# A change to a kernel

A Trainium2 kernel in Tile. Each change is traced through the code before it is run; then its result is given, and at the end why.

## The inputs

From the reference program:

~~~python
D_MODEL = 1024
BATCH = 1
SEQ = 1024
DEPTH = 2
N_MIXERS = 2
PLE_DIM = 256
CONV_DIM = D_MODEL
CONV_WIDTH = 31
HEAD_DIM = 64
HEADS_PER_GROUP = 8
DILATION_GROUPS = ((128, 1), (512, 4), (2048, 16))
N_GROUPS = len(DILATION_GROUPS)
QKV_DIM = N_GROUPS * HEADS_PER_GROUP * HEAD_DIM
ATTN_OUT_DIM = HEADS_PER_GROUP * HEAD_DIM
BLOCK = 128
ROPE_THETA = 500000.0
ROT_DIM = HEAD_DIM // 4
EPS = 1e-6
NEG_INF = -1e30
N_CONV_LAYERS = (DEPTH + 1) // 2
N_ATTN_LAYERS = DEPTH // 2
OUT_SCALE = (2.0 * DEPTH) ** -0.5
PLE_SCALE = 0.5
DEPTH_2 = 1
GRID_W = 64
NA_HEADS = 8
NA_HEAD_DIM = 64
NA_WIDTH = NA_HEADS * NA_HEAD_DIM
NA_ROWS = 8
NA_COLS = 16
RET_HEADS = 4
RET_QK_DIM = 64
RET_V_DIM = 2 * RET_QK_DIM
RET_QK_WIDTH = RET_HEADS * RET_QK_DIM
RET_V_WIDTH = RET_HEADS * RET_V_DIM
RET_CHUNK = 128
ROPE_BASE = 10000.0
MIX_WIDTH = NA_WIDTH + RET_V_WIDTH
IN_WIDTH = 3 * NA_WIDTH + 2 * RET_QK_WIDTH + 2 * RET_V_WIDTH
D_FF = 4 * D_MODEL
NEG = -1e30
F32 = jnp.float32
def setup_inputs(seed=0):
    out = dict(first_inputs(seed))
    for name, value in second_inputs(seed + 1).items():
        if name != "x":
            out[name + "_2"] = value
    return out
def setup_inputs(seed=0):
    import zlib
    import numpy as np
    out = dict(_drawn_inputs(seed))
    spreads = {}
    factors = {'norm_g': 8.0,
     'conv_dw_b': 6.37,
     'conv_ln_g': 8.0,
     'conv_ln_b': 8.0,
     'attn_q_norm': 8.0,
     'attn_k_norm': 8.0,
     'ple_norm_g': 64.0,
     'na_rpb_2': 200.0,
     'ret_norm_gain_2': 51.17,
     'norm_mix_2': 10.303,
     'norm_mlp_2': 51.744,
     'norm_final_2': 19.182}
    for name, (base, spread) in spreads.items():
        noise = np.random.default_rng([zlib.crc32(name.encode()), seed]).standard_normal(out[name].shape)
        drawn = base * np.exp(spread * noise) if base else spread * noise
        out[name] = __import__('jax').numpy.asarray(drawn.astype(out[name].dtype))
    for name, factor in factors.items():
        out[name] = (out[name] * factor).astype(out[name].dtype)
    return out
~~~

## The kernel

This version passes the check below. Parts that the changes do not touch are left out, as marked.

~~~python
import math
from contextlib import ExitStack
import numpy as np
import concourse.bass as bass
import concourse.tile as tile
from concourse import mybir
from concourse.masks import make_identity
F32 = mybir.dt.float32
FR = mybir.dt.float32r
BF = mybir.dt.bfloat16
I32 = mybir.dt.int32
AF = mybir.ActivationFunctionType
ALU = mybir.AluOpType
AX = mybir.AxisListType
PSUM = bass.MemoryType.PSUM
P = 128
S = 1024
D = 1024
KT = D // P
NT = S // P
EPS = 1e-6
NEG = -1e30
TAPS = 31
PAD = TAPS - 1
POOL_TAPS = 11
W_SIZE = 1024
W_PAIRS = 5
V_LG, V_LB, V_DB, N_VEC = range(4)
G_N0, G_P0, G_N1, G_P1, G_MIX, G_MLP, G_FIN = range(7)
class Kern:
    def __init__(self, tc, A):
        self.tc, self.nc, self.A = tc, tc.nc, A
        self.uid = 0
        self.dma_rr = 0
    def nm(self, s):
        self.uid += 1
        return f"{s}_{self.uid}"
    def pool(self, ctx, name, side=None, space=None, bufs=1):
        kw = dict(name=name, bufs=bufs, reuse_waits="tile")
        if side is not None:
            kw["side"] = side
        if space is not None:
            kw["space"] = space
        return ctx.enter_context(self.tc.tile_pool(**kw))
    def t(self, pool, shape, dt, tag, bufs=1):
        return pool.tile(shape, dt, tag=tag, name=self.nm(tag), bufs=bufs)
    def split(self, hi, lo, src, hi_eng="act", lo_eng="dve"):
        nc = self.nc
        if hi_eng == "act":
            nc.scalar.activation(hi, src, AF.Copy)
        elif hi_eng == "dve":
            nc.vector.tensor_copy(hi, src)
        else:
            nc.gpsimd.tensor_copy(hi, src)
        eng = nc.vector if lo_eng == "dve" else nc.gpsimd
        eng.tensor_tensor(out=lo, in0=src, in1=hi.bitcast(F32), op=ALU.subtract)
    def mm(self, *shape):
        return self.t(self.psm, list(shape) or [P, 512], F32, "mm", 2)
    def tr(self, *shape):
        return self.t(self.psm, list(shape) or [P, 4, P], F32, "tr", 2)
    def split_ps(self, hi, lo, src, scale=1.0):
        self.nc.scalar.activation(hi, src, AF.Copy, scale=scale)
        if scale == 1.0:
            self.nc.vector.tensor_tensor(out=lo, in0=src, in1=hi.bitcast(F32), op=ALU.subtract)
        else:
            self.nc.vector.scalar_tensor_tensor(out=lo, in0=src, scalar=scale, in1=hi.bitcast(F32),
                                                op0=ALU.mult, op1=ALU.subtract)
    def wpieces(self, src, kt, n, hi_eng="act", lo_eng="dve"):
        nc = self.nc
        per = W_SIZE // n
        got = []
        for k0 in range(0, kt, per):
            kk = min(per, kt - k0)
            st = self.t(self.wpool, [P, W_SIZE], F32, "ws", 2)
            nc.sync.dma_start(st[:, : kk * n], src[:, k0 * n : (k0 + kk) * n])
            pool, bufs = self.wpool, W_PAIRS
            if self.w_turn >= W_PAIRS:
                pool, bufs = self.wmore, self.n_more
            self.w_turn = (self.w_turn + 1) % (W_PAIRS + self.n_more)
            hi = self.t(pool, [P, W_SIZE], FR, "wh", bufs)
            lo = self.t(pool, [P, W_SIZE], FR, "wl", bufs)
            self.split(hi[:, : kk * n], lo[:, : kk * n], st[:, : kk * n], hi_eng, lo_eng)
            for k in range(kk):
                got.append((hi[:, k * n : (k + 1) * n], lo[:, k * n : (k + 1) * n]))
        return got
    def mm3(self, out, stat, mov, first, last):
        nc = self.nc
        (sh, sl), (mh, ml) = stat, mov
        nc.tensor.matmul(out, sh, mh, start=first, stop=False)
        nc.tensor.matmul(out, sh, ml, start=False, stop=False)
        nc.tensor.matmul(out, sl, mh, start=False, stop=last)
    def more_weights(self, ctx, n):
        self.n_more, self.w_turn = n, 0
        self.wmore = self.pool(ctx, self.nm("wmore"), side="left") if n else None
    def rstd(self, pool, ssq, n, width, tag="rstd"):
        nc = self.nc
        r = self.t(pool, [P, n], F32, tag, 4)
        nc.gpsimd.tensor_scalar(out=r, in0=ssq, scalar1=1.0 / width, scalar2=EPS, op0=ALU.mult, op1=ALU.add)
        nc.gpsimd.tensor_tensor(out=r, in0=r, in1=self.mhalf[:, :n], op=ALU.pow)
        return r
    def gain(self, pool, n, bufs=2):
        g = self.t(pool, [P, D], F32, "gain", bufs)
        self.nc.scalar.dma_start(g, self.A["gains"][n : n + 1, :].to_broadcast([P, D]))
        return g
    def normed(self, pool, x, gain, junk=None, bufs=2):
        nc = self.nc
        junk = self.t(*(junk or (pool, [P, D], BF, "junk", 1)))
        ssq = self.t(pool, [P, 1], F32, "ssq", 4)
        nc.scalar.activation(junk, x, AF.Square, accum_out=ssq)
        r = self.rstd(pool, ssq, 1, D, "rx")
        h = self.t(pool, [P, D], F32, "h", bufs)
        nc.vector.scalar_tensor_tensor(out=h, in0=x, scalar=r, in1=gain, op0=ALU.mult, op1=ALU.mult)
        return h
    def turn(self, h, hi, lo):
        nc = self.nc
        kt = h.shape[1] // P
        for k0 in range(0, kt, 4):
            kk = min(4, kt - k0)
            pt = self.tr()
            for k in range(kk):
                nc.tensor.transpose(pt[:, k, :], h[:, (k0 + k) * P : (k0 + k + 1) * P], self.ident)
            self.split_ps(hi(k0, kk), lo(k0, kk), pt[:, :kk, :])
    def full_dst(self, T, i):
        def g(k, kk):
            return T[:, k, i * P : (i + 1) * P] if kk == 1 else T[:, k : k + kk, i * P : (i + 1) * P]
        return g
    def tile_dst(self, T):
        def g(k, kk):
            return T[:, k, :] if kk == 1 else T[:, k : k + kk, :]
        return g
    def newH(self):
        return (self.t(self.hpool, [P, KT, S], FR, "Hh"), self.t(self.hpool, [P, KT, S], FR, "Hl"))
    def norm_into(self, pool, x, H, i, gain, junk=None):
        h = self.normed(pool, x, gain, junk)
        self.turn(h, self.full_dst(H[0], i), self.full_dst(H[1], i))
    def setup(self, ctx):
        nc, A = self.nc, self.A
# ... lines 138 to 145 left out
        self.psm = self.pool(ctx, "psm", space=PSUM)
        self.mhalf = self.t(c, [P, 16], F32, "mhalf")
        nc.gpsimd.memset(self.mhalf, -0.5)
def ple_proj(K, l, pp, pl):
    nc, A = K.nc, K.A
    w = [K.wpieces(A["ple_w_proj"][l, n], 2, 512) for n in range(2)]
    for i in range(NT):
        pi = K.t(pl, [P, 256], F32, "p", 2)
        nc.sync.dma_start(pi, A["p"][l, i * P : (i + 1) * P, :])
        ph = K.t(pl, [P, 2, P], FR, "ph", 2)
        pq = K.t(pl, [P, 2, P], FR, "pq", 2)
        K.turn(pi, K.tile_dst(ph), K.tile_dst(pq))
        for n in range(2):
            out = K.mm()
            for k in range(2):
                K.mm3(out, (ph[:, k, :], pq[:, k, :]), w[n][k], k == 0, k == 1)
            o = K.t(pl, [P, 512], F32, "sig", 3)
            nc.scalar.activation(o, out, AF.Copy)
            nc.sync.dma_start(pp[l][i * P : (i + 1) * P, n * 512 : (n + 1) * 512], o)
def layer0_segment(K, x_in, x1, x2, pp, zt, sg):
    with ExitStack() as ctx:
        K.more_weights(ctx, 3)
        pl = K.pool(ctx, "l0", side="right")
        ps = K.pool(ctx, "ps0", space=PSUM)
        conv_part(K, x_in, zt, sg, pp, pl, ps)
        return conv_out_part(K, x_in, zt, sg, pp, x1, x2, pl, ps)
def conv_part(K, x_in, zt, sg, pp, pl, ps):
    nc, A = K.nc, K.A
    H = K.newH()
    gn = K.gain(pl, G_N0)
    for i in range(NT):
        xi = K.t(pl, [P, D], F32, "x", 3)
        (nc.sync if i % 2 else nc.scalar).dma_start(xi, x_in[i * P : (i + 1) * P, :])
        K.norm_into(pl, xi, H, i, gn)
    dw = K.t(pl, [P, 8 * TAPS], F32, "dw")
    nc.scalar.dma_start(dw, A["dw"])
    def chan_gemm(w, n):
        out = K.mm()
        for k in range(KT):
            c = slice(n * 512, (n + 1) * 512)
            K.mm3(out, w[k], (H[0][:, k, c], H[1][:, k, c]), k == 0, k == KT - 1)
        return out
    ys = {}
    def ab(m):
        wb = K.wpieces(A["conv_w_in"][8 + m], KT, P)
        wa = K.wpieces(A["conv_w_in"][m], KT, P)
        y = K.t(pl, [P, PAD + S], F32, "y", 4)
        ys[m] = y
        nc.gpsimd.memset(y[:, :PAD], 0.0)
        for n in range(2):
            pb = chan_gemm(wb, n)
            sb = K.t(pl, [P, 512], F32, "sig", 3)
            nc.scalar.activation(sb, pb, AF.Sigmoid)
            pa = chan_gemm(wa, n)
            nc.vector.tensor_tensor(out=y[:, PAD + n * 512 : PAD + (n + 1) * 512], in0=pa, in1=sb, op=ALU.mult)
    def conv(m):
        y = ys.pop(m)
        acc = K.t(ps, [P, S], F32, "acc", 2)
        zp = K.t(pl, [P, S], F32, "pp", 2)
        nv = TAPS - POOL_TAPS
        for j in range(nv, TAPS):
            wj = dw[:, m * TAPS + j : m * TAPS + j + 1]
            if j == nv:
                nc.scalar.activation(zp, y[:, j : j + S], AF.Copy, scale=wj)
            else:
                tmp = K.t(pl, [P, S], F32, "x", 3)
                nc.scalar.activation(tmp, y[:, j : j + S], AF.Copy, scale=wj)
                nc.gpsimd.tensor_tensor(out=zp, in0=zp, in1=tmp, op=ALU.add)
        for j in range(nv):
            wj = dw[:, m * TAPS + j : m * TAPS + j + 1]
            if j == 0:
                nc.vector.tensor_scalar(out=acc, in0=y[:, j : j + S], scalar1=wj,
                                        scalar2=K.vec[:, V_DB * 8 + m : V_DB * 8 + m + 1],
                                        op0=ALU.mult, op1=ALU.add)
            else:
                nc.vector.scalar_tensor_tensor(out=acc, in0=y[:, j : j + S], scalar=wj, in1=acc,
                                               op0=ALU.mult, op1=ALU.add)
        nc.vector.tensor_tensor(out=zp, in0=acc, in1=zp, op=ALU.add)
        nc.sync.dma_start(zt[m], zp)
    def gate(m):
        w = K.wpieces(A["conv_w_in"][16 + m], KT, P)
        for n in range(2):
            pg = chan_gemm(w, n)
            g = K.t(pl, [P, 512], F32, "sig", 3)
            nc.scalar.activation(g, pg, AF.Silu)
            nc.sync.dma_start(sg[m][:, n * 512 : (n + 1) * 512], g)
    todo = [(ab, m) for m in range(8)] + [(gate, m) for m in range(8)] + [(lambda l: ple_proj(K, l, pp, pl), 0)]
    lead = {0: 3, 1: 4, 2: 5, 3: 7, 4: 9, 5: 11, 6: 13, 7: 16}
    n = 0
    for m in range(8):
        while n < lead[m]:
            todo[n][0](todo[n][1])
            n += 1
        conv(m)
    for f, a in todo[n:]:
        f(a)
class TokPhase:
    def __init__(self, K, w_src, kt, prep, done, pl, tags=("ah", "al")):
        self.K, self.w_src, self.kt, self.prep_f, self.done = K, w_src, kt, prep, done
        self.pl, self.tags = pl, tags
        self.act, self.w = {}, None
    def load(self):
        if self.w is None:
            self.w = [self.K.wpieces(self.w_src[n], self.kt, 512) for n in range(2)]
    def prep(self, i):
        K = self.K
        hi, lo = [K.t(self.pl, [P, self.kt, P], FR, t, 2 if self.tags[0] != self.tags[1] else 4) for t in self.tags]
        self.act[i] = (hi, lo, self.prep_f(i, hi, lo))
    def gemm(self, i):
        K = self.K
        self.load()
        hi, lo, more = self.act.pop(i)
        outs = []
        for n in range(2):
            out = K.mm()
            for k in range(self.kt):
                K.mm3(out, (hi[:, k, :], lo[:, k, :]), self.w[n][k], k == 0, k == self.kt - 1)
            outs.append(out)
        self.done(i, outs, more)
def run_tok(phases, ahead=2, fill=None):
    seq = [(p, i) for p in phases for i in range(NT)]
    for n in range(min(ahead, len(seq))):
        seq[n][0].prep(seq[n][1])
    if fill is not None:
        fill()
    for n, (p, i) in enumerate(seq):
        p.load()
        if n + ahead < len(seq):
            q, j = seq[n + ahead]
            q.prep(j)
        p.gemm(i)
def ple_phase(K, l, x1, x2, pp, gcol, pl, sh=None, **kw):
    nc, A = K.nc, K.A
    gp, gn = K.gain(pl, G_P0 if l == 0 else G_P1), K.gain(pl, gcol)
    junk = (sh, [P, D], BF, "h", 2) if sh else None
    def prep(i, hi, lo):
        xi = K.t(pl, [P, D], F32, "x", 3)
        nc.sync.dma_start(xi, x1[i * P : (i + 1) * P, :])
        h = K.normed(pl, xi, gp, junk)
        K.turn(h, K.tile_dst(hi), K.tile_dst(lo))
        return xi
    def done(i, outs, more):
        xi = more
        ppi = K.t(sh, [P, D], F32, "x", 2) if sh else K.t(pl, [P, D], F32, "pp", 2)
        nc.sync.dma_start(ppi, pp[l][i * P : (i + 1) * P, :])
        for n, out in enumerate(outs):
            c = slice(n * 512, (n + 1) * 512)
            s = K.t(sh or pl, [P, 512], F32, "sig", 3)
            nc.scalar.activation(s, out, AF.Sigmoid)
            nc.gpsimd.tensor_tensor(out=s, in0=s, in1=ppi[:, c], op=ALU.mult)
            nc.vector.tensor_tensor(out=xi[:, c], in0=xi[:, c], in1=s, op=ALU.add)
        nc.sync.dma_start(x2[i * P : (i + 1) * P, :], xi)
        if i == 0:
            ph.H = K.newH()
        K.norm_into(pl, xi, ph.H, i, gn, junk)
    ph = TokPhase(K, A["ple_w_gate"][l], KT, prep, done, pl, **kw)
    return ph
def residual(K, i, outs, x_old, x_new, pl, bufs=3):
    nc = K.nc
    xi = K.t(pl, [P, D], F32, "x", bufs)
    nc.sync.dma_start(xi, x_old[i * P : (i + 1) * P, :])
    for n, out in enumerate(outs):
        c = slice(n * 512, (n + 1) * 512)
        nc.vector.tensor_tensor(out=xi[:, c], in0=out, in1=xi[:, c], op=ALU.add)
    if x_new is not None:
        nc.sync.dma_start(x_new[i * P : (i + 1) * P, :], xi)
    return xi
def conv_out_part(K, x_in, zt, sg, pp, x1, x2, pl, ps):
    nc, A = K.nc, K.A
    def prep(i, hi, lo):
        z = K.t(pl, [P, KT, P], F32, "h", 2)
        g = K.t(pl, [P, KT, P], F32, "pp", 2)
        c = slice(i * P, (i + 1) * P)
        nc.sync.dma_start(z, zt.rearrange("m p t -> p m t")[:, :, c])
        nc.sync.dma_start(g, sg.rearrange("m p t -> p m t")[:, :, c])
        pt = K.t(ps, [P, KT, P], F32, "acc", 2)
        for m in range(KT):
            nc.tensor.transpose(pt[:, m, :], z[:, m, :], K.ident)
        st = K.t(pl, [P, 2, 6], F32, "st", 2)
        for n in range(2):
            nc.vector.bn_stats(st[:, n, :], pt[:, 4 * n : 4 * n + 4, :].rearrange("p a b -> p (a b)"))
        mv = K.t(pl, [P, 2], F32, "mv", 2)
        nc.vector.bn_aggr(mv, st.rearrange("p a b -> p (a b)"))
        r = K.rstd(pl, mv[:, 1:2], 1, 1.0, "rln")
        zn = K.t(pl, [P, KT, P], F32, "h", 2)
        nc.vector.tensor_scalar(out=zn, in0=pt, scalar1=mv[:, 0:1], scalar2=r,
                                op0=ALU.subtract, op1=ALU.mult)
        t = K.t(pl, [P, KT, P], F32, "x", 3)
        for k0 in range(0, KT, 4):
            pb = K.tr()
            for k in range(4):
                nc.tensor.transpose(pb[:, k, :], zn[:, k0 + k, :], K.ident)
            for k in range(4):
                m = k0 + k
                nc.scalar.activation(t[:, m, :], pb[:, k, :], AF.Silu,
                                     scale=K.vec[:, V_LG * 8 + m : V_LG * 8 + m + 1],
                                     bias=K.vec[:, V_LB * 8 + m : V_LB * 8 + m + 1])
        nc.vector.tensor_tensor(out=t, in0=t, in1=g, op=ALU.mult)
        K.split(hi, lo, t)
    def done(i, outs, more):
        residual(K, i, outs, x_in, x1, pl)
    def fill():
        ple_proj(K, 1, pp, pl)
    a = TokPhase(K, A["conv_w_out"], KT, prep, done, pl, tags=("y", "y"))
    b = ple_phase(K, 0, x1, x2, pp, G_N1, pl, tags=("y", "y"))
    run_tok([a, b], fill=fill)
    return b.H
DIL = (1, 4, 16)
ROT = 16
INV_FREQ = [float(v) for v in (np.float32(1.0) / np.power(np.float32(500000.0), np.arange(0, 16, 2, dtype=np.float32) / np.float32(16)))]
TWO_PI = 2.0 * math.pi
RND = 12582912.0
def two_pi_parts():
    a = np.float32(6.28125)
    b = np.float32(np.frombuffer((np.array([TWO_PI - float(a)], np.float32).view(np.uint32) & np.uint32(0xFFFFF000)).tobytes(), np.float32)[0])
    c = np.float32(TWO_PI - float(a) - float(b))
    return float(a), float(b), float(c)
def rope_tables(K, pl, sh):
    nc, A = K.nc, K.A
    n = 24 * 8
    pi = K.t(pl, [P, 24], I32, "posi")
    nc.sync.dma_start(pi, A["pos"])
    pf = K.t(pl, [P, 24], F32, "posf")
    nc.vector.tensor_copy(pf, pi)
    ang = K.t(sh, [P, 8, 24], F32, "sig", 3)
    for f in range(8):
        nc.vector.tensor_scalar(out=ang[:, f, :], in0=pf, scalar1=INV_FREQ[f], scalar2=None, op0=ALU.mult)
    trig = []
    pa, pb, pc = two_pi_parts()
    for which in range(2):
        shift = 0.25 if which == 0 else 0.0
        q = K.t(sh, [P, 8, 24], F32, "h", 2)
        r = K.t(pl, [P, 8, 24], F32, "trig", 2)
        nc.vector.tensor_scalar(out=q, in0=ang, scalar1=1.0 / TWO_PI, scalar2=shift, op0=ALU.mult, op1=ALU.add)
# ... lines 380 to 384 left out
        if which == 0:
            nc.vector.tensor_scalar(out=r, in0=r, scalar1=math.pi / 2, scalar2=None, op0=ALU.add)
        nc.vector.tensor_scalar(out=r, in0=r, scalar1=3.1415925, scalar2=-3.1415925, op0=ALU.min, op1=ALU.max)
        nc.scalar.activation(r, r, AF.Sin)
        trig.append(r)
    cos, sin = trig
    gn = K.t(pl, [P, 2, 64], F32, "qkg")
    nc.sync.dma_start(gn, A["qk_gain"])
    TC = K.t(pl, [P, 24, 2, 16], F32, "TC")
    TS = K.t(pl, [P, 24, 2, 16], F32, "TS")
# ... lines 395 to 404 left out
def attn_segment(K, H, y_dram, sh):
    nc, tc, A = K.nc, K.tc, K.A
# ... lines 407 to 409 left out
    with ExitStack() as ctx:
        K.more_weights(ctx, 3)
        pl = K.pool(ctx, "attn", side="right")
# ... lines 413 to 417 left out
        masks = [mask01, mask01, mask2]
        gn, TC, TS = rope_tables(K, pl, sh)
        KRh = K.t(pl, [P, 2, 4, P], FR, "KRh")
        KRl = K.t(pl, [P, 2, 4, P], FR, "KRl")
        def tokens(g, s):
            if g == 2:
                return slice(s, S, 8)
            if g == 1:
                return slice(s // 2 + 512 * (s % 2), 512 * (s % 2 + 1), 4)
            return slice(s * P, (s + 1) * P)
        def stat(g, s):
            return lambda k: (H[0][:, k, tokens(g, s)], H[1][:, k, tokens(g, s)])
        def stage_a(c, g, hh, s, w):
# ... lines 431 to 446 left out
            V = K.t(pl, [P, 4, P], FR, "V", 4)
# ... lines 448 to 467 left out
        def stage_b(c, g, hh, s, cur, prev):
# ... lines 469 to 482 left out
            if g == last[hh]:
                G = K.t(sh, [P, D], F32, "x", 2)[:, : 3 * 264].rearrange("p (n d) -> p n d", n=3)
# ... lines 485 to 490 left out
            for pr in range(2):
                pe = K.t(pl, [P, 2, 256], F32, "pe", 3)
                sps = [K.t(ps, [P, 256], F32, "s", 2) for _ in range(2)]
                for a in range(2):
                    qh, ql = cur["Q"][0][64 * a : 64 * a + 64, pr, :], cur["Q"][1][64 * a : 64 * a + 64, pr, :]
                    K.mm3(sps[a][:, :nk], (qh, ql), (kk(KRh, a, pr), kk(KRl, a, pr)), True, True)
                for a in range(2):
                    h = 2 * pr + a
                    nc.vector.tensor_tensor_reduce(out=pe[:, a, :nk], in0=sps[a][:, :nk], in1=mk, scale=-0.125, scalar=3e38,
                                                   op0=ALU.add, op1=ALU.min, accum_out=go[:, 256 + h : 257 + h])
                    nc.scalar.activation(pe[:, a, :nk], pe[:, a, :nk], AF.Exp, scale=-1.0,
                                         bias=go[:, 256 + h : 257 + h], accum_out=go[:, 260 + h : 261 + h])
                pt = K.t(ps, [P, 2, 2, P], F32, "pt", 1)
                for a in range(2):
                    for b in range(nb):
                        nc.tensor.transpose(pt[:, a, b, :], pe[:, a, b * P : (b + 1) * P], K.ident)
                Th = K.t(sh, [P, 2, 2, P], FR, "ah", 2)
                Tl = K.t(sh, [P, 2, 2, P], FR, "al", 2)
                K.split_ps(Th[:, :, :nb, :], Tl[:, :, :nb, :], pt[:, :, :nb, :])
                for a in range(2):
# ... lines 511 to 517 left out
            if g == last[hh]:
                combine(g, hh, s, G)
            else:
                nc.sync.dma_start(gdram[g, hh][tokens(g, s), :], go)
        def combine(g, hh, s, G):
            nm = G[:, :, 256:260]
            mn = K.t(pl, [P, 4], F32, "cmn", 2)
            nc.vector.tensor_reduce(out=mn, in_=nm.rearrange("p g h -> p h g"), op=ALU.min, axis=AX.X)
            e = K.t(pl, [P, 3, 4], F32, "ce", 2)
            nc.vector.tensor_tensor(out=e, in0=mn.unsqueeze(1).to_broadcast([P, 3, 4]), in1=nm, op=ALU.subtract)
# ... lines 528 to 534 left out
            for n in range(3):
                v = G[:, n, 0:256].rearrange("p (h d) -> p h d", h=4)
                nc.gpsimd.tensor_tensor(out=v, in0=v, in1=e[:, n, :].unsqueeze(2).to_broadcast([P, 4, 64]), op=ALU.mult)
            y = K.t(pl, [P, 256], F32, "y", 2)
            nc.vector.tensor_tensor(out=y, in0=G[:, 0, 0:256], in1=G[:, 1, 0:256], op=ALU.add)
            nc.vector.tensor_tensor(out=y, in0=y, in1=G[:, 2, 0:256], op=ALU.add)
            nc.sync.dma_start(y_dram[tokens(g, s), hh * 256 : (hh + 1) * 256], y)
        c = {"n": 0}
        steps = [(g, hh, s) for g, hh in passes for s in range(NT)]
        ws = {}
        def weights(g, hh):
            if (g, hh) not in ws:
                ws.clear()
                a = A["attn_w_qkv"][g * 2 + hh]
                ws[(g, hh)] = K.wpieces(a[:, : KT * 512], KT, 512), K.wpieces(a[:, KT * 512 :], KT, 256)
            return ws[(g, hh)]
        def run_a(n):
            g, hh, s = steps[n]
            r = stage_a(c, g, hh, s, weights(g, hh))
            c["n"] += 1
            return r
        done = {0: run_a(0)}
        for n, (g, hh, s) in enumerate(steps):
            if n + 1 < len(steps):
                done[n + 1] = run_a(n + 1)
            has_prev = (g == 0 and s > 0) or (g == 1 and s % 2 == 1)
            stage_b(c, g, hh, s, done[n], done[n - 1] if has_prev else None)
            done.pop(n - 1, None)
def attn_out_segment(K, H, y_dram, pp, x2, x3, x4, sh):
    nc, A = K.nc, K.A
    with ExitStack() as ctx:
        K.more_weights(ctx, 3)
        pl = K.pool(ctx, "tok1", side="right")
        wg = K.wpieces(A["attn_w_gate"], KT, 512)
        def prep(i, hi, lo):
            y = K.t(sh, [P, 512], F32, "h", 2)
            t = slice(i * P, (i + 1) * P)
            nc.sync.dma_start(y, y_dram[t, :])
            out = K.mm()
            for k in range(KT):
                K.mm3(out, (H[0][:, k, t], H[1][:, k, t]), wg[k], k == 0, k == KT - 1)
            g = K.t(sh, [P, 512], F32, "sig", 3)
            nc.scalar.activation(g, out, AF.Silu)
            nc.vector.tensor_tensor(out=y, in0=y, in1=g, op=ALU.mult)
            K.turn(y, K.tile_dst(hi), K.tile_dst(lo))
        def done(i, outs, more):
            residual(K, i, outs, x2, x3, sh, 2)
        a = TokPhase(K, A["attn_w_out"], 4, prep, done, sh)
        b = ple_phase(K, 1, x3, x4, pp, G_MIX, pl, sh)
        run_tok([a, b])
        return b.H
NA_BAND = (0, 8, 24, 32)
def decay_tables(K, pl):
    nc, A = K.nc, K.A
    z = K.t(pl, [P, 8], F32, "z")
    nc.sync.dma_start(z, A["decay"])
    cv = K.t(pl, [P, 4], F32, "cvec")
    nc.sync.dma_start(cv, A["ret_idx"])
    diff = K.t(pl, [P, 2, P], F32, "raw", 2)
    nc.sync.dma_start(diff, A["ret_diff"])
    e = K.t(pl, [P, 8], F32, "dec_e")
    nc.scalar.activation(e, z, AF.Exp)
    ts = lambda out, a, s1, s2, o0, o1: nc.vector.tensor_scalar(out=out, in0=a, scalar1=s1, scalar2=s2, op0=o0, op1=o1)
    tt = lambda out, a, b, op: nc.vector.tensor_tensor(out=out, in0=a, in1=b, op=op)
    new = lambda n: K.t(pl, [P, 8], F32, n)
    es, s, s2, a, b, m = new("es"), new("ss"), new("s2"), new("sa"), new("sb8"), new("sm")
    nc.vector.tensor_scalar(out=es, in0=e, scalar1=0.5, scalar2=None, op0=ALU.min)
    ts(a, es, -1.0, 2.0, ALU.mult, ALU.add)
    nc.vector.reciprocal(a, a)
    tt(s, es, a, ALU.mult)
    tt(s2, s, s, ALU.mult)
    nc.vector.memset(a, 1.0 / 19.0)
    for n in range(17, 0, -2):
        tt(a, a, s2, ALU.mult)
        nc.vector.tensor_scalar(out=a, in0=a, scalar1=1.0 / n, scalar2=None, op0=ALU.add)
    tt(a, a, s, ALU.mult)
    nc.vector.tensor_scalar(out=a, in0=a, scalar1=-2.0, scalar2=None, op0=ALU.mult)
    ts(b, e, -1.0, 1.0, ALU.mult, ALU.add)
    nc.vector.tensor_scalar(out=b, in0=b, scalar1=1e-30, scalar2=None, op0=ALU.max)
    nc.scalar.activation(b, b, AF.Ln)
# ... lines 615 to 619 left out
    DT = K.t(pl, [P, 4, P], F32, "DT")
# ... lines 621 to 625 left out
    nc.vector.tensor_scalar(out=DT, in0=DT, scalar1=0.125, scalar2=None, op0=ALU.mult)
    xi = K.t(pl, [P, 4, 2], F32, "xi")
    ze = K.t(pl, [P, 4, 2], F32, "ze")
    cd = K.t(pl, [P, 4], F32, "cd")
    for d in range(2):
        l = lg[:, 4 * d : 4 * d + 4]
        nc.vector.tensor_scalar(out=xi[:, :, d], in0=l, scalar1=cv[:, d : d + 1], scalar2=None, op0=ALU.mult)
        nc.vector.tensor_scalar(out=ze[:, :, d], in0=l, scalar1=cv[:, 2 + d : 3 + d], scalar2=None, op0=ALU.mult)
        nc.vector.tensor_scalar(out=cd[64 * d : 64 * d + 64, :], in0=lg[64 * d : 64 * d + 64, 4 * d : 4 * d + 4],
                                scalar1=128.0, scalar2=None, op0=ALU.mult)
    nc.scalar.activation(xi, xi, AF.Exp)
    nc.scalar.activation(ze, ze, AF.Exp)
    nc.vector.tensor_scalar(out=ze, in0=ze, scalar1=0.125, scalar2=None, op0=ALU.mult)
    nc.scalar.activation(cd, cd, AF.Exp)
    return DT, xi, ze, cd
def mix_segment(K, H, mix, sgd):
    nc, tc, A = K.nc, K.tc, K.A
    nvd = tc.dram_tile([S, 8, P], FR, name="nvd")
    nqd = tc.dram_tile([4, 2, 2, P, S], FR, name="nqd")
    with ExitStack() as ctx:
# ... lines 646 to 649 left out
        def tok_gemm(name, i):
            if name not in w:
                w[name] = K.wpieces(A[name], KT, 512)
            out = K.mm()
            t = slice(i * P, (i + 1) * P)
            for k in range(KT):
                K.mm3(out, (H[0][:, k, t], H[1][:, k, t]), w[name][k], k == 0, k == KT - 1)
            return out
        def nv(i):
            out = tok_gemm("w_in2_nv", i).rearrange("p (h d) -> p h d", h=8)
            v = K.t(ev, [P, 8, 2, 64], FR, "ev", 2)
            K.split_ps(v[:, :, 0, :], v[:, :, 1, :], out)
            nc.gpsimd.dma_start(nvd[i * P : (i + 1) * P], v.rearrange("p h x d -> p h (x d)"))
        def nqk(pr, which, n):
            name = f"nqk{pr}{which}"
# ... lines 665 to 677 left out
        def rgate(half, i):
            name = f"rg{half}"
            if name not in w:
                w[name] = K.wpieces(A["w_in2_rg"][half], KT, 256)
            out = K.mm(P, 256)
            t, c = slice(i * P, (i + 1) * P), slice(half * 256, (half + 1) * 256)
            for k in range(KT):
                K.mm3(out, (H[0][:, k, t], H[1][:, k, t]), w[name][k], k == 0, k == KT - 1)
            g = K.t(ev, [P, 256], F32, "ev", 2)
            nc.scalar.activation(g, out, AF.Copy)
            nc.sync.dma_start(sgd[t, c], g)
        nqks = [[(nqk, (pr, wh, n)) for wh in range(2) for n in range(2)] for pr in range(4)]
        rgs = [(rgate, (half, i)) for half in range(2) for i in range(NT)]
        todo = [(nv, (i,)) for i in range(NT)] + nqks[0]
        def fill(n):
            for _ in range(min(n, len(todo))):
                f, a = todo.pop(0)
                f(*a)
# ... lines 696 to 703 left out
        with ExitStack() as c2:
            neighbourhood(K, mix, nvd, nqd, plan, K.pool(c2, "na", side="right"), ps)
def retention(K, mix, tok_gemm, fill, pl, ps):
    nc, tc, A = K.nc, K.tc, K.A
    DT, xi, ze, cd = decay_tables(K, pl)
# ... lines 709 to 759 left out
    def zeros():
        z = K.t(pl, [P, 4, P], F32, "raw", 2)
        nc.gpsimd.memset(z, 0.0)
        return z
# ... lines 764 to 785 left out
        sh = K.t(pl, [P, 4, P], FR, "rsh", 2)
# ... lines 787 to 815 left out
def neighbourhood(K, mix, nvd, nqd, plan, pl, ps):
    nc, tc, A = K.nc, K.tc, K.A
    mixv = mix.rearrange("(r c) f -> r c f", c=64)
    vv = nvd.rearrange("(b r c) h e -> r c b (h e)", b=4, r=4)
    def load(pr):
        qk = []
        for which in range(2):
            t = [K.t(pl, [P, S], FR, "nqk", 8) for _ in range(2)]
            for x in range(2):
                nc.gpsimd.dma_start(t[x], nqd[pr, which, x])
            qk.append(t)
        VB = K.t(pl, [P, 4, 4, 2 * P], FR, "VB", 2)
        for cb in range(4):
            for row in range(4):
                lo = NA_BAND[cb]
                nc.gpsimd.dma_start(VB[32 * row : 32 * row + 32, cb],
                                    vv[row, lo : lo + 32, :, 2 * pr * P : 2 * (pr + 1) * P])
        return qk, VB
    def attend(pr, got):
        ((qh, ql), (kh, kl)), VB = got
        nxt = None
        for ab in range(2):
            bias = []
            for a in range(2):
                b = K.t(pl, [P, 3, 384], F32, "bias", 2)
                nc.sync.dma_start(b, A["na_bias"][2 * pr + a, :, ab])
                bias.append(b)
            for cb in range(4):
                lo = NA_BAND[cb]
                step = 4 * ab + cb
                if step in plan[pr]:
                    f, args = plan[pr][step]
                    f(*args)
                if step == 5 and pr < 3:
                    nxt = load(pr + 1)
                o = K.t(ps, [P, 2, P], F32, "o", 2)
                og = K.t(pl, [P, 2, 64], F32, "no", 2)
                for a in range(2):
                    r = slice(64 * a, 64 * a + 64)
                    qv = lambda T: T[r, (4 * ab + cb) * P : (4 * ab + cb + 1) * P]
                    kv = lambda T: T[r].rearrange("p (r c) -> p r c", c=64)[:, 4 * ab : 4 * ab + 12, lo : lo + 32]
                    sp = K.t(ps, [P, 384], F32, "s", 2)
                    K.mm3(sp, (qv(qh), qv(ql)), (kv(kh), kv(kl)), True, True)
                    pe = K.t(pl, [P, 384], F32, "npe", 3)
                    ms = K.t(pl, [P, 3], F32, "nms", 4)
                    nc.vector.tensor_tensor_reduce(out=pe, in0=sp, in1=bias[a][:, (0, 1, 1, 2)[cb], :], scale=-1.0, scalar=3e38,
                                                   op0=ALU.add, op1=ALU.min, accum_out=ms[:, 0:1])
                    nc.scalar.activation(pe, pe, AF.Exp, scale=-1.0, bias=ms[:, 0:1], accum_out=ms[:, 1:2])
                    pt = K.tr(P, 3, P)
# ... lines 865 to 868 left out
                    K.split_ps(Th, Tl, pt)
                    for b in range(3):
                        vb = VB[:, cb, ab + b, a * P : (a + 1) * P]
                        nc.tensor.matmul(o[:, a, :], Th[:, b, :], vb, start=b == 0, stop=False)
                        nc.tensor.matmul(o[:, a, 0:64], Tl[:, b, :], vb[:, 0:64], start=False, stop=b == 2)
                    rd = ms[:, 2:3]
                    nc.vector.reciprocal(rd, ms[:, 1:2])
                    nc.scalar.activation(og[:, a, :], o[:, a, 64:128], AF.Copy, scale=rd)
                    nc.vector.scalar_tensor_tensor(out=og[:, a, :], in0=o[:, a, 0:64], scalar=rd, in1=og[:, a, :],
                                                   op0=ALU.mult, op1=ALU.add)
                nc.sync.dma_start(mixv[8 * ab : 8 * ab + 8, 16 * cb : 16 * cb + 16, pr * P : (pr + 1) * P], og)
        return nxt
    got = load(0)
    for pr in range(4):
        got = attend(pr, got)
def mix_out_segment(K, mix, sgd, x4, x5):
    nc, A = K.nc, K.A
    with ExitStack() as ctx:
        K.more_weights(ctx, 3)
        pl = K.pool(ctx, "tok2", side="right")
        gm = K.gain(pl, G_MLP, 1)
        rgain = K.t(pl, [P, 512], F32, "rgain")
        nc.sync.dma_start(rgain, A["ret_gain"])
        H = K.newH()
        def prep(i, hi, lo):
            y = K.t(pl, [P, D], F32, "y", 2)
            nc.sync.dma_start(y, mix[i * P : (i + 1) * P, :])
            g = K.t(pl, [P, 512], F32, "gs", 2)
            nc.sync.dma_start(g, sgd[i * P : (i + 1) * P, :])
            nc.gpsimd.tensor_tensor(out=y[:, 512:1024], in0=y[:, 512:1024], in1=rgain, op=ALU.mult)
            nc.scalar.activation(g, g, AF.Silu)
            nc.vector.tensor_tensor(out=y[:, 512:1024], in0=y[:, 512:1024], in1=g, op=ALU.mult)
            K.turn(y, K.tile_dst(hi), K.tile_dst(lo))
        def done(i, outs, more):
            xi = residual(K, i, outs, x4, x5, pl)
            K.norm_into(pl, xi, H, i, gm)
        run_tok([TokPhase(K, A["w_out2"], KT, prep, done, pl)])
    return H
def mlp_segment(K, x5, H, out):
    nc, tc, A = K.nc, K.tc, K.A
    with ExitStack() as ctx:
        K.more_weights(ctx, 1)
        pl = K.pool(ctx, "mlp", side="right")
        ps = K.pool(ctx, "ps6", space=PSUM)
        xs = []
        for i in range(NT):
            xi = K.t(pl, [P, D], F32, "xres", NT)
            nc.sync.dma_start(xi, x5[i * P : (i + 1) * P, :])
            xs.append(xi)
        gf = K.gain(pl, G_FIN, 1)
        NF = 4096 // P
        def up(f):
            w = K.wpieces(A["w_up"][f], KT, P)
            uh = K.t(pl, [P, S], FR, "uh", 4)
            ul = K.t(pl, [P, S], FR, "ul", 4)
            for n in range(2):
                c = slice(n * 512, (n + 1) * 512)
                o = K.mm()
                for k in range(KT):
                    K.mm3(o, w[k], (H[0][:, k, c], H[1][:, k, c]), k == 0, k == KT - 1)
                r = K.t(pl, [P, 512], F32, "relu", 2)
                nc.scalar.activation(r, o, AF.Relu)
                nc.vector.tensor_tensor(out=r, in0=o, in1=r, op=ALU.mult)
                K.split(uh[:, c], ul[:, c], r)
            return uh, ul
        def down(us, f0):
            ws = [K.wpieces(A["w_down"][f0 + j], 1, D)[0] for j in range(len(us))]
            for i in range(NT):
                for n in range(2):
                    c = slice(n * 512, (n + 1) * 512)
                    o = K.t(ps, [P, 512], F32, "acc", 4)
                    for j, (uh, ul) in enumerate(us):
                        t = slice(i * P, (i + 1) * P)
                        K.mm3(o, (uh[:, t], ul[:, t]), (ws[j][0][:, c], ws[j][1][:, c]), j == 0, j == len(us) - 1)
                    nc.vector.tensor_tensor(out=xs[i][:, c], in0=o, in1=xs[i][:, c], op=ALU.add)
        us = [up(0), up(1)]
        for f in range(0, NF, 2):
            nxt = [up(f + 2), up(f + 3)] if f + 2 < NF else None
            down(us, f)
            us = nxt
        for i in range(NT):
            junk = K.t(pl, [P, D], BF, "junk", 1)
            ssq = K.t(pl, [P, 1], F32, "ssq", 4)
            nc.scalar.activation(junk, xs[i], AF.Square, accum_out=ssq)
            r = K.rstd(pl, ssq, 1, D, "rx")
            nc.vector.scalar_tensor_tensor(out=xs[i], in0=xs[i], scalar=r, in1=gf, op0=ALU.mult, op1=ALU.mult)
            nc.sync.dma_start(out[i * P : (i + 1) * P, :], xs[i])
def dump(K, src, out):
    with ExitStack() as c2:
        pl = K.pool(c2, "dump", side="right")
        for i in range(NT):
            o = K.t(pl, [P, D], F32, "o", 2)
            K.nc.sync.dma_start(o[:, :src.shape[1]], src[i * P : (i + 1) * P, :])
            K.nc.sync.dma_start(out[i * P : (i + 1) * P, :src.shape[1]], o[:, :src.shape[1]])
def first_norm(K, x, gcol):
    H = K.newH()
    with ExitStack() as c:
        pl = K.pool(c, "norm", side="right")
        gcol = K.gain(pl, gcol)
        for i in range(NT):
            xi = K.t(pl, [P, D], F32, "x", 2)
            K.nc.scalar.dma_start(xi, x[i * P : (i + 1) * P, :])
            K.norm_into(pl, xi, H, i, gcol)
    return H
def program(tc, A, out, upto=99, start=0):
    K = Kern(tc, A)
    def dram(name, shape):
        return tc.dram_tile(shape, F32, name=name)
    with ExitStack() as ctx:
        K.setup(ctx)
        x0 = A["x"]
        pp = [dram(f"pp{l}", [S, D]) for l in range(2)]
        x1, x2, x3, x4 = [dram(f"x{j}", [S, D]) for j in range(1, 5)]
        y = dram("y", [S, 512])
        if start == 0:
            zt, sg = dram("zt", [KT, P, S]), dram("sg", [KT, P, S])
            H1 = layer0_segment(K, x0, x1, x2, pp, zt, sg)
            if upto == 0:
                return dump(K, x2, out)
        if start == 1:
            H1 = first_norm(K, x0, G_N1)
        if start <= 1:
            with ExitStack() as c2:
                sh = K.pool(c2, "both", side="right")
                attn_segment(K, H1, y, sh)
                if upto == 1:
                    return dump(K, y, out)
                H2 = attn_out_segment(K, H1, y, pp, x2, x3, x4, sh)
        if start == 2:
            H2 = first_norm(K, x0, G_MIX)
            x4 = x0
        mix, sgd = dram("mix", [S, D]), dram("sgd", [S, 512])
        if start <= 2:
            mix_segment(K, H2, mix, sgd)
            if upto == 2:
                return dump(K, mix, out)
            x5 = dram("x5", [S, D])
            H3 = mix_out_segment(K, mix, sgd, x4, x5)
        else:
            H3 = first_norm(K, x0, G_MLP)
            x5 = x0
        mlp_segment(K, x5, H3, out)
def chunked(w, n):
    k, m = w.shape
    return np.ascontiguousarray(
        w.reshape(k // P, P, m // n, n).transpose(2, 1, 0, 3).reshape(m // n, P, (k // P) * n))
def cols(v):
    return np.asarray(v).reshape(8, P).T
def token_order(g, s):
    p = np.arange(P)
    if g == 0:
        return P * s + p
    if g == 1:
        return s // 2 + 4 * (P * (s % 2) + p)
    return s + 8 * p
# ... lines 1024 to 1077 left out
    tiles = []
# ... lines 1079 to 1090 left out
def kernel(**inputs):
    import concourse.bacc as bacc
    from concourse.bass_utils import run_bass_kernel_spmd
    arrays = {"in_" + k: v for k, v in host(inputs).items()}
    nc = bacc.Bacc("TRN2", target_bir_lowering=False, num_devices=1)
    A = {n[3:]: nc.dram_tensor(n, a.shape, mybir.dt.from_np(a.dtype), kind="ExternalInput").ap()
         for n, a in arrays.items()}
    out = nc.dram_tensor("out", (S, D), F32, kind="ExternalOutput").ap()
    with tile.TileContext(nc, schedule_with_timeline_sim=True) as tc:
        program(tc, A, out)
    r = run_bass_kernel_spmd(nc, [arrays], core_ids=[0])
    return r.results[0]["out"].reshape(1, S, D)
~~~

## The check

Each version is built for the chip and then run in the instruction-level simulator with its race detector on. The run must end, and the outputs must be finite and agree with the reference within bounds. A version can fail by a data race, a semaphore race, a deadlock, NaN or inf, wrong values, a read of memory that it has not written, or a refusal by the build. The simulator fills memory that was never written with NaN and refuses most reads of bytes that still belong to an earlier tile. Tile gives a tile its slot at its first write; tiles of one tag take their slots in the order in which the code first writes them, while other ready work may be reordered; a deadlock over slots is found when the kernel is built.

## Change 1, to the kernel above

~~~diff
--- before.py
+++ after.py
@@ -251,29 +251,43 @@
         K = self.K
         hi, lo = [K.t(self.pl, [P, self.kt, P], FR, t, 2 if self.tags[0] != self.tags[1] else 4) for t in self.tags]
         self.act[i] = (hi, lo, self.prep_f(i, hi, lo))
-    def gemm(self, i):
+    def gemm(self, i, n):
         K = self.K
         self.load()
-        hi, lo, more = self.act.pop(i)
-        outs = []
-        for n in range(2):
-            out = K.mm()
-            for k in range(self.kt):
-                K.mm3(out, (hi[:, k, :], lo[:, k, :]), self.w[n][k], k == 0, k == self.kt - 1)
-            outs.append(out)
-        self.done(i, outs, more)
-def run_tok(phases, ahead=2, fill=None):
+        hi, lo, more = self.act[i]
+        out = K.mm()
+        for k in range(self.kt):
+            K.mm3(out, (hi[:, k, :], lo[:, k, :]), self.w[n][k], k == 0, k == self.kt - 1)
+        if n == 1:
+            self.act.pop(i)
+        self.done(i, n, out, more)
+def run_tok(phases, fill=None):
     seq = [(p, i) for p in phases for i in range(NT)]
-    for n in range(min(ahead, len(seq))):
-        seq[n][0].prep(seq[n][1])
+    ready = 0
+    def prep(upto):
+        nonlocal ready
+        while ready < min(len(seq), upto):
+            q, j = seq[ready]
+            q.prep(j)
+            ready += 1
+    prep(2)
     if fill is not None:
         fill()
-    for n, (p, i) in enumerate(seq):
-        p.load()
-        if n + ahead < len(seq):
-            q, j = seq[n + ahead]
-            q.prep(j)
-        p.gemm(i)
+    for m, (p, i) in enumerate(seq):
+        if i == 0:
+            p.load()
+        if i in (0, NT - 2):
+            prep(m + 2)
+            p.gemm(i, 0)
+            p.gemm(i + 1, 0)
+            p.gemm(i, 1)
+            prep(m + 3)
+            p.gemm(i + 1, 1)
+            prep(m + 4)
+        elif i not in (1, NT - 1):
+            prep(m + 3)
+            p.gemm(i, 0)
+            p.gemm(i, 1)
 def ple_phase(K, l, x1, x2, pp, gcol, pl, sh=None, **kw):
     nc, A = K.nc, K.A
     gp, gn = K.gain(pl, G_P0 if l == 0 else G_P1), K.gain(pl, gcol)
@@ -284,32 +298,39 @@
         h = K.normed(pl, xi, gp, junk)
         K.turn(h, K.tile_dst(hi), K.tile_dst(lo))
         return xi
-    def done(i, outs, more):
-        xi = more
-        ppi = K.t(sh, [P, D], F32, "x", 2) if sh else K.t(pl, [P, D], F32, "pp", 2)
-        nc.sync.dma_start(ppi, pp[l][i * P : (i + 1) * P, :])
-        for n, out in enumerate(outs):
-            c = slice(n * 512, (n + 1) * 512)
-            s = K.t(sh or pl, [P, 512], F32, "sig", 3)
-            nc.scalar.activation(s, out, AF.Sigmoid)
-            nc.gpsimd.tensor_tensor(out=s, in0=s, in1=ppi[:, c], op=ALU.mult)
-            nc.vector.tensor_tensor(out=xi[:, c], in0=xi[:, c], in1=s, op=ALU.add)
+    def done(i, n, out, more):
+        xi, c = more, slice(n * 512, (n + 1) * 512)
+        if n == 0:
+            ppi[i] = K.t(sh, [P, D], F32, "x", 2) if sh else K.t(pl, [P, D], F32, "pp", 2)
+            nc.sync.dma_start(ppi[i], pp[l][i * P : (i + 1) * P, :])
+        s = K.t(sh or pl, [P, 512], F32, "sig", 3)
+        nc.scalar.activation(s, out, AF.Sigmoid)
+        nc.gpsimd.tensor_tensor(out=s, in0=s, in1=ppi[i][:, c], op=ALU.mult)
+        nc.vector.tensor_tensor(out=xi[:, c], in0=xi[:, c], in1=s, op=ALU.add)
+        if n == 0:
+            return
         nc.sync.dma_start(x2[i * P : (i + 1) * P, :], xi)
         if i == 0:
             ph.H = K.newH()
         K.norm_into(pl, xi, ph.H, i, gn, junk)
+    ppi = {}
     ph = TokPhase(K, A["ple_w_gate"][l], KT, prep, done, pl, **kw)
     return ph
-def residual(K, i, outs, x_old, x_new, pl, bufs=3):
-    nc = K.nc
-    xi = K.t(pl, [P, D], F32, "x", bufs)
-    nc.sync.dma_start(xi, x_old[i * P : (i + 1) * P, :])
-    for n, out in enumerate(outs):
-        c = slice(n * 512, (n + 1) * 512)
+class Residual:
+    def __init__(self, K, x_old, x_new, pl, bufs=3):
+        self.K, self.x_old, self.x_new, self.pl, self.bufs = K, x_old, x_new, pl, bufs
+        self.x = {}
+    def __call__(self, i, n, out):
+        K, nc, t, c = self.K, self.K.nc, slice(i * P, (i + 1) * P), slice(n * 512, (n + 1) * 512)
+        if n == 0:
+            self.x[i] = K.t(self.pl, [P, D], F32, "x", self.bufs)
+            nc.sync.dma_start(self.x[i], self.x_old[t, :])
+        xi = self.x[i]
         nc.vector.tensor_tensor(out=xi[:, c], in0=out, in1=xi[:, c], op=ALU.add)
-    if x_new is not None:
-        nc.sync.dma_start(x_new[i * P : (i + 1) * P, :], xi)
-    return xi
+        if n == 0:
+            return None
+        nc.sync.dma_start(self.x_new[t, :], xi)
+        return self.x.pop(i)
 def conv_out_part(K, x_in, zt, sg, pp, x1, x2, pl, ps):
     nc, A = K.nc, K.A
     def prep(i, hi, lo):
@@ -342,8 +363,9 @@
                                      bias=K.vec[:, V_LB * 8 + m : V_LB * 8 + m + 1])
         nc.vector.tensor_tensor(out=t, in0=t, in1=g, op=ALU.mult)
         K.split(hi, lo, t)
-    def done(i, outs, more):
-        residual(K, i, outs, x_in, x1, pl)
+    add = Residual(K, x_in, x1, pl)
+    def done(i, n, out, more):
+        add(i, n, out)
     def fill():
         ple_proj(K, 1, pp, pl)
     a = TokPhase(K, A["conv_w_out"], KT, prep, done, pl, tags=("y", "y"))
@@ -577,8 +599,9 @@
             nc.scalar.activation(g, out, AF.Silu)
             nc.vector.tensor_tensor(out=y, in0=y, in1=g, op=ALU.mult)
             K.turn(y, K.tile_dst(hi), K.tile_dst(lo))
-        def done(i, outs, more):
-            residual(K, i, outs, x2, x3, sh, 2)
+        add = Residual(K, x2, x3, sh, 2)
+        def done(i, n, out, more):
+            add(i, n, out)
         a = TokPhase(K, A["attn_w_out"], 4, prep, done, sh)
         b = ple_phase(K, 1, x3, x4, pp, G_MIX, pl, sh)
         run_tok([a, b])
@@ -899,9 +922,11 @@
             nc.scalar.activation(g, g, AF.Silu)
             nc.vector.tensor_tensor(out=y[:, 512:1024], in0=y[:, 512:1024], in1=g, op=ALU.mult)
             K.turn(y, K.tile_dst(hi), K.tile_dst(lo))
-        def done(i, outs, more):
-            xi = residual(K, i, outs, x4, x5, pl)
-            K.norm_into(pl, xi, H, i, gm)
+        add = Residual(K, x4, x5, pl)
+        def done(i, n, out, more):
+            xi = add(i, n, out)
+            if xi is not None:
+                K.norm_into(pl, xi, H, i, gm)
         run_tok([TokPhase(K, A["w_out2"], KT, prep, done, pl)])
     return H
 def mlp_segment(K, x5, H, out):
@@ -917,20 +942,20 @@
             xs.append(xi)
         gf = K.gain(pl, G_FIN, 1)
         NF = 4096 // P
-        def up(f):
-            w = K.wpieces(A["w_up"][f], KT, P)
-            uh = K.t(pl, [P, S], FR, "uh", 4)
-            ul = K.t(pl, [P, S], FR, "ul", 4)
+        def up(fs):
+            ws = [K.wpieces(A["w_up"][f], KT, P) for f in fs]
+            us = [[K.t(pl, [P, S], FR, u, 4) for u in ("uh", "ul")] for f in fs]
             for n in range(2):
                 c = slice(n * 512, (n + 1) * 512)
-                o = K.mm()
-                for k in range(KT):
-                    K.mm3(o, w[k], (H[0][:, k, c], H[1][:, k, c]), k == 0, k == KT - 1)
-                r = K.t(pl, [P, 512], F32, "relu", 2)
-                nc.scalar.activation(r, o, AF.Relu)
-                nc.vector.tensor_tensor(out=r, in0=o, in1=r, op=ALU.mult)
-                K.split(uh[:, c], ul[:, c], r)
-            return uh, ul
+                for w, (uh, ul) in zip(ws, us):
+                    o = K.mm()
+                    for k in range(KT):
+                        K.mm3(o, w[k], (H[0][:, k, c], H[1][:, k, c]), k == 0, k == KT - 1)
+                    r = K.t(pl, [P, 512], F32, "relu", 2)
+                    nc.scalar.activation(r, o, AF.Relu)
+                    nc.vector.tensor_tensor(out=r, in0=o, in1=r, op=ALU.mult)
+                    K.split(uh[:, c], ul[:, c], r)
+            return us
         def down(us, f0):
             ws = [K.wpieces(A["w_down"][f0 + j], 1, D)[0] for j in range(len(us))]
             for i in range(NT):
@@ -941,11 +966,10 @@
                         t = slice(i * P, (i + 1) * P)
                         K.mm3(o, (uh[:, t], ul[:, t]), (ws[j][0][:, c], ws[j][1][:, c]), j == 0, j == len(us) - 1)
                     nc.vector.tensor_tensor(out=xs[i][:, c], in0=o, in1=xs[i][:, c], op=ALU.add)
-        us = [up(0), up(1)]
+        us = up(range(4))
         for f in range(0, NF, 2):
-            nxt = [up(f + 2), up(f + 3)] if f + 2 < NF else None
-            down(us, f)
-            us = nxt
+            down(us[:2], f)
+            us = us[2:] + (up((f + 4, f + 5)) if f + 4 < NF else [])
         for i in range(NT):
             junk = K.t(pl, [P, D], BF, "junk", 1)
             ssq = K.t(pl, [P, 1], F32, "ssq", 4)
~~~

### Trace

1. Hunks in diff order.
 - `TokPhase.gemm(i, n)`: one half per call, one `K.mm()` tile each; `self.act` popped at n == 1.
 - `run_tok`: a counter `ready`, `prep(upto)`, paired order for i in (0, 6), the old order for i = 2..5.
 - `ple_phase.done(i, n, ...)`: `ppi` dict, tags "pp"/"x", "sig", `ph.H` at n == 1.
 - `Residual`: holds the "x" tile between the halves.
 - `conv_out_part`, `attn_out_segment`, `mix_out_segment`: callbacks adapted.
 - `mlp_segment`: `up(fs)` makes several hidden blocks with the halves outermost; the driver loop becomes `down`, then `up((f + 4, f + 5))`. Tags "wh"/"wl", "uh"/"ul", "relu", "mm".

2. `run_tok` by hand, 16 entries. `prep(2)` prepares 0, 1. m=0: `p.load()`, `prep(2)` does nothing, gemm (0,0), (1,0), (0,1), then `prep(3)` makes entry 2, gemm (1,1), `prep(4)` makes entry 3. m=1 is skipped. m=2: `prep(5)` makes 4, gemm (2,0), (2,1). m=3 makes 5, m=4 makes 6, m=5 makes 7 (`ready` = 8). m=6: `prep(8)` does nothing, gemm (6,0), (7,0), (6,1), `prep(9)` makes entry 8 (second phase, tile 0), gemm (7,1), `prep(10)` makes 9. m=8 loads the second weights and repeats. m=13 makes 15, and m=14 runs the last pair with nothing to prepare. Each tile gets both halves once, and every act exists before its gemm.

3. Does the last pair of a phase mix weights? `p.gemm(i + 1, ...)` uses the same `p`, because i = 6 and 7 share a phase. `self.w[n]` is set by `p.load()` at i == 0. The indices hold.

4. Activation slots: do three live acts meet two slots? In the pair, entry 2 is prepared after gemm (0,1), the last reader of act 0, and entry 3 after gemm (1,1). At m=2, entry 4 is prepared while 2 and 3 are live, with "ah"/"al" at 2, or "y" at 4 for two tiles per act. The `split_ps` or `K.split` writes of entry 4 wait for gemm (2,0) and (2,1). Those need weights, acts already written and two "mm" slots. In `attn_out_segment` the "mm" tile of entry 4 is drained by the Silu before any act write, so it does not depend on the blocked slot. The gemms therefore proceed and free the act. No cycle.

5. "x" at 3 slots in `conv_out_part`. First-write order: t0, t1, x0, x1, t2, t3, t4, x2. With x0 and x1 held, t2 takes the third slot; t3 comes after x0 is stored. At m=2, t4 may sit until act 2 is free, while x2 takes a slot left by x0, x1 or t2, all finished by instructions written earlier. At the boundary the order is t7, x5, x6, x7, xi8, xi9: xi8 needs t7 or x5 gone, and t7 needs only gemm (5,1). xi9 follows gemm (7,1), after x6 and x7 end. Three slots suffice.

6. The second phase holds xi from prep to norm. At m=8, xi8 and xi9 are live; gemm (0,1) finishes xi8, then xi10 takes the third slot. gemm (1,1) finishes xi9, then xi11. At m=10, xi10, xi11 and xi12 are live: exactly 3. xi13 follows gemm (10,1), which ends xi10.

7. `ppi` has two slots. In the first pair `ppi[0]` and `ppi[1]` are both live, which is 2. The next is `ppi[2]`, after both ended. In `attn_out_segment` the tag is `sh` "x" with 2 slots, shared with `Residual(K, x2, x3, sh, 2)`. Order x6, x7, ppi0, ppi1: x6 and x7 end at gemm (6,1) and (7,1), before `ppi[0]`. The dict survives, but no later line reads an old entry. "sig" tiles die within each call.

8. "tr" at 2 and "h" at 2: can the norm in `done` stand behind a blocked prep? At m=10 the turn of entry 12 fills both "tr" tiles, and its splits wait for gemm (10,1). That gemm touches no "tr" tile, and the norm's transposes come after it. In the pairs, prep runs only after the act slot's readers are written. This settles without a loop.

9. Weights. kt=8, n=512: per = 2, 4 pieces per half, 8 in all, against 5 + 3 slots. In `attn_out_segment`, `wg` takes 4 and phase a takes 4; entry 7, the last reader of `wg`, is prepared at m=5, before the second load. That load comes after gemm (7,1), so all eight slots drain. In `conv_out_part` the two pieces of `ple_proj` are consumed in `fill` before the load.

10. DRAM order: entry 8 reads `x1` rows 0..127, stored in gemm (0,1) of the first phase; entry 9 reads rows 128..255, stored in gemm (1,1). Tile tracks both through the DRAM tile. `ph.H = K.newH()` comes in b's `done(0, 1)`; in `attn_out_segment` the old H is last read by entry 7's prep. The single H slot frees before the new first write. `b.H` exists on return.

11. `Residual`: n == 0 allocates and loads both halves of the row, adds columns 0..511, returns None. n == 1 adds 512..1023, stores and pops. `mix_out_segment` norms only when `xi is not None`, so every column is summed first. All callers give a real `x_new`. The add reads one PSUM input and one SBUF input on VectorE; the Trainium skill's PSUM page limits VectorE to one PSUM tensor input, which is kept.

12. PSUM: each half has its own "mm" tile and its own `start` on the first matmul. The 24 products of a half in the kt=8 phases (12 where kt=4) are written together, so no group in that bank is interrupted. Bits cleared by `first_mm` cover one bank, by the skill's PSUM page, and live tiles have separate banks.

13. MLP, first trip: `up(range(4))` takes 4 one-piece weights (per = 1024 // 128 = 8) at turns 0..3, against 5 + 1 slots. The two "ws" staging tiles free after each split. "uh" and "ul" get 4 tiles each, first written in order f = 0, 1, 2, 3 at n = 0. Each `o` is drained by Relu and multiply.

14. Steady state: `down(us[:2], 0)` takes turns 4 and 5. Then `up((4, 5))` takes turns 0 and 1, whose readers were the first up, and "uh" slots whose readers are down(0). Middle, f=14: `down` uses blocks 14, 15, and 18, 19 are made while 16, 17 wait. Live blocks never exceed 4. Could an early matmul of blocks 4, 5 hold both "mm" tiles for ever? Their splits need down(0), which uses "acc", `xs` and pieces allocated first, so it runs. End: f=26 makes 30, 31; f=28 adds `[]`; f=30 consumes the last pair. All 32 blocks pair with `w_down[f0 + j]`.

15. Types and names: `up` returns a list of `[uh, ul]`, so `us[2:] + ...` joins lists and `for j, (uh, ul)` unpacks. Inner `us` and `ws` are locals. `nonlocal ready` is bound in `run_tok`. Each half of `uh` and `ul` is written before `down` reads any `t` slice. No tag grows in bytes or count.

16. Parts of `attn_out_segment`'s neighbours (`stage_a`, `retention`, `setup`) are left out; the printed hunks touch none of them.

17. Weighing: no fault found. The riskiest new access is the residual or xi tile held across the paired halves while another prep takes a slot; `prep(m + 3)` standing after `p.gemm(i, 1)` closes it. The same sums are formed in the same order per element. The forecast is that the version builds and agrees; the remaining doubt is a scheduler interaction over slots.

Verdict before the run: it passes the check (chance of passing: 93 in 100).

### Result

The version passed the check.

## Why change 1 passed

A near version deadlocked:

~~~text
DeadlockException: Deadlock detected!
Tile ws_625_3598 (needed by I-3599, InstDMACopy from kernel.py::75) is waiting for a slot of tag 'ws' of pool 'w' (bufs=2); all of that tag's slots are held by ws_465_2674, ws_468_2680.
Tile wh_466_2676 (needed by I-2678, InstActivation from kernel.py::50) is waiting for a slot of tag 'wh' of pool 'w' (bufs=5); all of that tag's slots are held by wh_394_2440, wh_397_2446, wh_400_2452, wh_412_2476, wh_415_2482.
Tile y_441_2580 (needed by I-2625, InstActivation from kernel.py::50) is waiting for a slot of tag 'y' of pool 'l0' (bufs=4); all of that tag's slots are held by y_417_2486, y_418_2487, y_429_2533, y_430_2534.
[cut]
~~~

From that version to this one:

~~~diff
--- before.py
+++ after.py
@@ -262,23 +262,31 @@
             self.act.pop(i)
         self.done(i, n, out, more)
-def run_tok(phases, ahead=2, fill=None):
+def run_tok(phases, fill=None):
     seq = [(p, i) for p in phases for i in range(NT)]
     ready = 0
+    def prep(upto):
+        nonlocal ready
+        while ready < min(len(seq), upto):
+            q, j = seq[ready]
+            q.prep(j)
+            ready += 1
+    prep(2)
+    if fill is not None:
+        fill()
     for m, (p, i) in enumerate(seq):
         if i == 0:
             p.load()
-        if i in (1, NT - 1):
-            continue
-        pair = i in (0, NT - 2)
-        while ready < min(len(seq), m + ahead + (2 if pair else 1)):
-            q, j = seq[ready]
-            q.prep(j)
-            ready += 1
-        if fill is not None:
-            fill()
-            fill = None
-        for n in range(2):
-            for j in (i, i + 1) if pair else (i,):
-                p.gemm(j, n)
+        if i in (0, NT - 2):
+            prep(m + 2)
+            p.gemm(i, 0)
+            p.gemm(i + 1, 0)
+            p.gemm(i, 1)
+            prep(m + 3)
+            p.gemm(i + 1, 1)
+            prep(m + 4)
+        elif i not in (1, NT - 1):
+            prep(m + 3)
+            p.gemm(i, 0)
+            p.gemm(i, 1)
 def ple_phase(K, l, x1, x2, pp, gcol, pl, sh=None, **kw):
     nc, A = K.nc, K.A
~~~

It could most easily have broken over slots in `run_tok`. `fill` runs `ple_proj`, which needs two "wh" pieces, while `conv_w_out` takes all eight (5 + 3). In this version `fill()` stands before `p.load()`, so the load waits only for readers already written.

The near version loaded first, then prepared four entries, then filled. Its names fit: the five listed holders of "wh" end at `wh_415`, the tiles of the first two acts follow (`y_417`, `y_418`, `y_429`, `y_430`), then the waiting `y_441`, then fill's `ws_465` and `wh_466`. The weights free only after gemms whose "mm" tiles are first written after fill's "mm" tiles, and those need `wh_466`. That closes a cycle; the "mm" link is likely.

`y_441` waits because two tiles per act give only two acts in four slots. Now `prep(m + 3)` and `prep(m + 4)` follow `p.gemm(i, 1)` and `p.gemm(i + 1, 1)`.

By the same order, the old pair at m=8 would write `xi11` while 8, 9 and 10 hold the three "x" slots, and tile 8's norm would need an "h" tile behind entry 11's: likely a second cycle, not run. The deciding rule, first-write order within a tag, is stated with the check.

The trace in hindsight. The forecast was right. Step 9 decided it: eight pieces against 5 + 3 slots, with the two pieces of `ple_proj` consumed in `fill` before the load. Steps 4 to 6 and 8 recount correctly: two acts in four "y" slots, and three "x" tiles at m=10. Step 17 ranks the held x tile above the weights, whereas the near run's message shows both weight and act slots blocked. Step 16 only lists left-out parts, and no step rests on them. The result settles the doubt over a scheduler interaction over slots for this build. It settles nothing about the chip.

To carry over. When a loop over tiles with rotating slots is reordered, check for each tag that everything freeing a slot is written before the next first write that needs it, or does not depend on that write by data, slots or first-write order within a tag, including work such as `fill` that shares the weight and PSUM tags.
